# Expert loop: the final layer norm split into a sum step and a normalising step one turn later, on the Vector and Activation queues

A Trainium2 kernel in raw Bass, reviewed for correctness before it was run.

## The reference

~~~python
import jax, jax.numpy as jnp
from jax import lax
import numpy as np
D_MODEL = 1024
BATCH = 1
SEQ = 2048
DEPTH = 1
D_MIX = D_MODEL
D_POOL = D_MIX // 2
POOL_WINDOWS = (2, 4, 8, 16)
N_POOL_GROUPS = len(POOL_WINDOWS)
POOL_GROUP = D_POOL // N_POOL_GROUPS
D_CONV = D_MIX - D_POOL
CONV_WIDTH = 3
D_PROJ = D_POOL + 3 * D_CONV
N_EXPERTS = 16
N_EXPERT_GROUPS = 4
EXPERTS_PER_GROUP = N_EXPERTS // N_EXPERT_GROUPS
TOP_K = 2
D_EXPERT = D_MODEL // 2
EXPERT_BLOCK = 128
ALPHA = float((2 * DEPTH) ** 0.25)
BETA = float((8 * DEPTH) ** -0.25)
LN_EPS = 1e-5
kernel_name = "hybrid_pool_conv_grouped_moe_deepnorm"
def layer_norm(x, g, b):
    xf = x.astype(jnp.float32)
    mu = jnp.mean(xf, axis=-1, keepdims=True)
    xc = xf - mu
    var = jnp.mean(xc * xc, axis=-1, keepdims=True)
    return (xc * lax.rsqrt(var + LN_EPS) * g + b).astype(x.dtype)
def causal_multiscale_pool(v, pool_w, pool_scale):
    bsz, s, _ = v.shape
    vf = v.astype(jnp.float32)
    csum = jnp.cumsum(vf, axis=1)
    n_avail = jnp.arange(1, s + 1, dtype=jnp.float32)
    outs = []
    for g, win in enumerate(POOL_WINDOWS):
        sl = slice(g * POOL_GROUP, (g + 1) * POOL_GROUP)
        cg = csum[..., sl]
        prev = jnp.pad(cg, ((0, 0), (win, 0), (0, 0)))[:, :s]
        mean = (cg - prev) / jnp.minimum(n_avail, float(win))[None, :, None]
        outs.append(mean - vf[..., sl])
    pooled = jnp.stack(outs, axis=2).astype(v.dtype)
    mixed = jnp.einsum("bsgc,gcd->bsgd", pooled, pool_w).reshape(bsz, s, D_POOL)
    return mixed * pool_scale
def gated_short_conv(gate_b, gate_c, u, conv_w, conv_b):
    z = gate_c * u
    y = lax.conv_general_dilated(
        z, conv_w[:, None, :], window_strides=(1,), padding=[(CONV_WIDTH - 1, 0)],
        dimension_numbers=("NWC", "WIO", "NWC"), feature_group_count=D_CONV)
    return gate_b * (y + conv_b)
def hybrid_mixer(h, w_in, pool_w, pool_scale, conv_w, conv_b, w_out):
    proj = h @ w_in
    v = proj[..., :D_POOL]
    gb = proj[..., D_POOL:D_POOL + D_CONV]
    gc = proj[..., D_POOL + D_CONV:D_POOL + 2 * D_CONV]
    u = proj[..., D_POOL + 2 * D_CONV:]
    pool_out = causal_multiscale_pool(v, pool_w, pool_scale)
    conv_out = gated_short_conv(gb, gc, u, conv_w, conv_b)
    return jnp.concatenate([pool_out, conv_out], axis=-1) @ w_out
def grouped_moe(x, w_router, router_bias, w1, w3, w2):
    t, d = x.shape
    probs = jax.nn.softmax((x @ w_router).astype(jnp.float32), axis=-1)
    sel = probs + router_bias.astype(jnp.float32)
    grp_score = lax.top_k(sel.reshape(t, N_EXPERT_GROUPS, EXPERTS_PER_GROUP), 2)[0].sum(-1)
    gidx = jnp.argmax(grp_score, axis=-1)
    gmask = jnp.arange(N_EXPERT_GROUPS)[None, :] == gidx[:, None]
    emask = jnp.repeat(gmask, EXPERTS_PER_GROUP, axis=1)
    _, eidx = lax.top_k(jnp.where(emask, sel, -jnp.inf), TOP_K)
    gate = jnp.take_along_axis(probs, eidx, axis=-1)
    gate = gate / jnp.sum(gate, axis=-1, keepdims=True)
    m = t * TOP_K
    flat_e = eidx.reshape(m).astype(jnp.int32)
    flat_tok = jnp.arange(m, dtype=jnp.int32) // TOP_K
    order = jnp.argsort(flat_e, stable=True)
    e_sorted = flat_e[order]
    counts = jnp.bincount(flat_e, length=N_EXPERTS)
    starts = jnp.cumsum(counts) - counts
    padded = ((counts + EXPERT_BLOCK - 1) // EXPERT_BLOCK) * EXPERT_BLOCK
    pend = jnp.cumsum(padded)
    pstarts = pend - padded
    rank = jnp.arange(m, dtype=jnp.int32) - starts[e_sorted]
    dest_sorted = (pstarts[e_sorted] + rank).astype(jnp.int32)
    dest = jnp.zeros((m,), jnp.int32).at[order].set(dest_sorted)
    n_rows = ((m + EXPERT_BLOCK - 1) // EXPERT_BLOCK + N_EXPERTS) * EXPERT_BLOCK
    n_blocks = n_rows // EXPERT_BLOCK
    xbuf = jnp.zeros((n_rows, d), x.dtype).at[dest].set(x[flat_tok])
    blk_start = jnp.arange(n_blocks, dtype=jnp.int32) * EXPERT_BLOCK
    blk_e = jnp.minimum(jnp.searchsorted(pend, blk_start, side="right"), N_EXPERTS - 1)
    def expert_block(args):
        xb, e = args
        hid = jax.nn.silu(xb @ w1[e]) * (xb @ w3[e])
        return hid @ w2[e]
    ybuf = lax.map(expert_block, (xbuf.reshape(n_blocks, EXPERT_BLOCK, d), blk_e))
    ybuf = ybuf.reshape(n_rows, d)
    y = ybuf[dest].reshape(t, TOP_K, d) * gate[..., None].astype(x.dtype)
    return jnp.sum(y, axis=1)
def setup_inputs(seed: int = 0) -> dict:
    key = jax.random.key(seed)
    ks = jax.random.split(key, 20)
    f32 = jnp.float32
    nrm = lambda k, shape: jax.random.normal(k, shape, f32)
    return {
        "x": nrm(ks[0], (BATCH, SEQ, D_MODEL)),
        "ln_in_g": 1.0 + 0.02 * nrm(ks[1], (D_MODEL,)),
        "ln_in_b": 0.02 * nrm(ks[2], (D_MODEL,)),
        "w_in": nrm(ks[3], (DEPTH, D_MODEL, D_PROJ)) * D_MODEL ** -0.5,
        "pool_w": nrm(ks[4], (DEPTH, N_POOL_GROUPS, POOL_GROUP, POOL_GROUP)) * POOL_GROUP ** -0.5,
        "pool_scale": 1.0 + 0.1 * nrm(ks[5], (DEPTH, D_POOL)),
        "conv_w": nrm(ks[6], (DEPTH, CONV_WIDTH, D_CONV)) * CONV_WIDTH ** -0.5,
        "conv_b": 0.02 * nrm(ks[7], (DEPTH, D_CONV)),
        "w_out": nrm(ks[8], (DEPTH, D_MIX, D_MODEL)) * (D_MIX ** -0.5 * BETA),
        "ln1_g": 1.0 + 0.02 * nrm(ks[9], (DEPTH, D_MODEL)),
        "ln1_b": 0.02 * nrm(ks[10], (DEPTH, D_MODEL)),
        "w_router": nrm(ks[11], (D_MODEL, N_EXPERTS)) * D_MODEL ** -0.5,
        "router_bias": 0.01 * nrm(ks[12], (N_EXPERTS,)),
        "exp_w1": nrm(ks[13], (DEPTH, N_EXPERTS, D_MODEL, D_EXPERT)) * D_MODEL ** -0.5,
        "exp_w3": nrm(ks[14], (DEPTH, N_EXPERTS, D_MODEL, D_EXPERT)) * D_MODEL ** -0.5,
        "exp_w2": nrm(ks[15], (DEPTH, N_EXPERTS, D_EXPERT, D_MODEL)) * (D_EXPERT ** -0.5 * BETA),
        "ln2_g": 1.0 + 0.02 * nrm(ks[16], (DEPTH, D_MODEL)),
        "ln2_b": 0.02 * nrm(ks[17], (DEPTH, D_MODEL)),
    }
def reference(x, ln_in_g, ln_in_b, w_in, pool_w, pool_scale, conv_w, conv_b, w_out,
              ln1_g, ln1_b, w_router, router_bias, exp_w1, exp_w3, exp_w2, ln2_g, ln2_b):
    bsz, s, d = x.shape
    h = layer_norm(x, ln_in_g, ln_in_b)
    for l in range(DEPTH):
        mix = hybrid_mixer(h, w_in[l], pool_w[l], pool_scale[l], conv_w[l], conv_b[l], w_out[l])
        h = layer_norm(ALPHA * h + mix, ln1_g[l], ln1_b[l])
        ffn = grouped_moe(h.reshape(bsz * s, d), w_router, router_bias,
                          exp_w1[l], exp_w3[l], exp_w2[l]).reshape(bsz, s, d)
        h = layer_norm(ALPHA * h + ffn, ln2_g[l], ln2_b[l])
    return h
_drawn_inputs = setup_inputs
def setup_inputs(seed=0):
    import zlib
    import numpy as np
    out = dict(_drawn_inputs(seed))
    spreads = {}
    factors = {}
    for name, (base, spread) in spreads.items():
        noise = np.random.default_rng([zlib.crc32(name.encode()), seed]).standard_normal(out[name].shape)
        drawn = base * np.exp(spread * noise) if base else spread * noise
        out[name] = __import__('jax').numpy.asarray(drawn.astype(out[name].dtype))
    for name, factor in factors.items():
        out[name] = (out[name] * factor).astype(out[name].dtype)
    return out
~~~

## The kernel before

This version passed the check below.

Parts that the change does not touch are left out, as marked.

~~~python
from contextlib import ExitStack
import numpy as np
import concourse.bass as bass
import concourse.mybir as mybir
F32 = mybir.dt.float32
F32R = mybir.dt.float32r
I32 = mybir.dt.int32
U32 = mybir.dt.uint32
ACT = mybir.ActivationFunctionType
ALU = mybir.AluOpType
AX = mybir.AxisListType
P = 128
SEQ = 2048
D = 1024
KT = D // P
CHUNK = 512
NCH = SEQ // CHUNK
TPC = CHUNK // P
NT = SEQ // P
WINDOWS = (2, 4, 8, 16)
NG = len(WINDOWS)
HIST = 16
CONV_W = 3
NE = 16
NEG = 4
EPG = NE // NEG
DE = 512
FT = DE // P
ALPHA = float(2.0 ** 0.25)
EPS = 1e-5
UNIT = 2048
RING = 8
RING1 = 4
CU = 12
EU = 6
MU = NCH * CU
NB = 48
NBP = NB + 1
HOT_T = NT // 2
LAST = 4096.0
BIG = 1.0e30
DVE_PER_CHUNK = 62
ALIGN = 128
PHASE = 512
class Chain:
# ... lines 46 to 57 left out
    def leave(self, turns):
        assert self.n - self.at == self.per, (self.n - self.at, self.per)
        self.turn, self.n = None, self.at + turns * self.per
def carry(eng, sem):
    eng.sem_inc(sem, 1)
def build(nc, x, ln_in_g, ln_in_b, w_in, pool_w, pool_scale, conv_w, conv_b, w_out, ln1_g, ln1_b,
          w_router, router_bias, exp_w1, exp_w3, exp_w2, ln2_g, ln2_b, out):
    h0_dram = nc.dram_tensor("h0_scratch", (SEQ, D), F32).ap()
    h1_dram = nc.dram_tensor("h1_scratch", (SEQ, D), F32).ap()
    sum_dram = nc.dram_tensor("sum_scratch", (SEQ, D), F32).ap()
# ... lines 68 to 73 left out
    with ExitStack() as ctx:
        def sb(name, shape, dt=F32):
            return ctx.enter_context(nc.sbuf_tensor(name, shape, dt))
        def sem(name):
            return ctx.enter_context(nc.semaphore(name))
# ... lines 79 to 95 left out
        table = sb("table", [P, 2, NBP], I32)
        nblocks = sb("nblocks", [P, 3], I32)
        half = sb("half", [P, 1])
        ARENA = 15488
# ... lines 100 to 102 left out
        LOW = ARENA - (EU - 2) * UNIT
        class Place:
            def __init__(self, at=arena_at, end=arena_at + 4 * LOW):
                self.at, self.end = at, end
            def __call__(self, name, shape, dt=F32):
                size = 4 * int(np.prod(shape[1:]))
                step = ALIGN if size >= 512 else 32
                self.at = (self.at + step - 1) // step * step
                t = nc.alloc_sbuf_tensor_at(name, shape, dt, offset=self.at)
                self.at += 4 * int(np.prod(shape[1:]))
                assert self.at <= self.end, (name, self.at - self.end)
                return t
# ... lines 115 to 143 left out
        NTE = [P, NT, NE]
# ... lines 145 to 218 left out
        acc = [ctx.enter_context(nc.psum_tensor(f"acc{i}", [P, 512], F32)) for i in range(4)]
        aux = ctx.enter_context(nc.psum_tensor("aux", [P, 512], F32))
        tp = [ctx.enter_context(nc.psum_tensor(f"tp{i}", [P, 4, P], F32)) for i in range(2)]
        logits = ctx.enter_context(nc.psum_tensor("logits", [P, 512], F32))
# ... lines 223 to 268 left out
        s_pool_c = sem("pool_chain")
        s_dve_past = sem("dve_past")
        s_pool_past = sem("pool_past")
        s_act_past = sem("act_past")
# ... lines 273 to 308 left out
        s_fn = sem("final_normed")
        s_fo = sem("final_rows")
        s_store = sem("stored")
        block = ctx.enter_context(nc.Block())
        def bc(ap, n=P):
            return ap.rearrange("(a d) -> a d", a=1).to_broadcast([n, ap.shape[0]])
        N_CONST = 7
# ... lines 316 to 364 left out
        def _(pe):
# ... lines 366 to 395 left out
            def tr_tile(c, t):
                pe.wait_ge(s_h, c * TPC + t + 1)
                if not (isinstance(c, int) and c == 0 and t < 2):
                    pe.wait_ge(s_trlo, (c * TPC + t) * 2)
                if t == 0 and not (isinstance(c, int) and c <= 1):
                    pe.wait_ge(s_h1tc, (c - 1) * TPC * 2)
                transpose_tile(hres[:, t, :] if isinstance(c, int) and c == 0 else hrow[:, t % 2, :], s_tr,
                               first_banks[t] if isinstance(c, int) and c == 0 else tp)
            def pool_map(c, g):
                if isinstance(c, int) and c == 0 and g == 0:
                    pe.wait_ge(s_pw, 2)
                    pe.wait_ge(s_const, 16 * N_CONST)
                pe.wait_ge(s_polo, c * NG + g + 1)
                if not (isinstance(c, int) and c == 0 and g == 0):
                    pe.wait_ge(s_mix, (c * NG + g) * 2)
                three(aux[:], pw_hi[:, g, :], pw_lo[:, g, :], mix_v[0][:, g, :], mix_v[1][:, g, :], True, True)\
# ... lines 412 to 424 left out
            LAST = NCH - 1
# ... lines 426 to 528 left out
            def x_tile(b):
                pe.wait_ge(s_gat, b * 16 + 16)
                if not (isinstance(b, int) and b == 0):
                    pe.wait_ge(s_xtlo, b * 2)
                transpose_tile(xg[:], s_xt)
# ... lines 534 to 552 left out
            def hid_tile(b):
                pe.wait_ge(s_hid, b + 1)
                if not (isinstance(b, int) and b == 0):
                    pe.wait_ge(s_htlo, b)
                for q in range(FT):
                    mm = nc.tensor.transpose(aux[:, q * P:(q + 1) * P], hid[:, q * P:(q + 1) * P], ident[:])
                mm.then_inc(s_htr, 1)
            pe.wait_ge(s_tab, 1)
            nb = pe.value_load(nblocks[0:1, 0:1], min_val=NE, max_val=NB)
            pe.sem_inc(s_w2, 1)
            x_tile(0)
# ... lines 564 to 568 left out
            with pe.Fori(1, nb) as b:
                e_of = pe.value_load(table[0:1, 0, bass.ds(b, 1)], min_val=0, max_val=NE - 1)
                pe.wait_ge(s_xtlo, b * 2 + 2)
                pe.wait_ge(s_silu, b)
# ... lines 573 to 575 left out
                x_tile(b + 1)
                pe_of = pe.value_load(table[0:1, 0, bass.ds(b - 1, 1)], min_val=0, max_val=NE - 1)
                pe.wait_ge(s_htlo, b)
                pe.wait_ge(s_y, b)
# ... lines 580 to 585 left out
        def _(act):
# ... lines 587 to 592 left out
            def unit_ahead(c, j, last):
# ... lines 594 to 597 left out
                landed = (c * (CU // 2) + (ja // 2) + 1) * 32
                if not (isinstance(c, int) and c == 0 and j == 0):
                    if j == 0:
                        act.wait_ge(s_out, c * 2 * TPC)
# ... lines 602 to 609 left out
            def tr_hi(c, t):
                for b in range(2):
                    act.wait_ge(s_tr, (c * TPC + t) * 2 + b + 1)
                    bank = first_banks[t] if isinstance(c, int) and c == 0 else tp
                    nc.scalar.copy(ht_v[0][:, 4 * b:4 * b + 4, t * P:(t + 1) * P], bank[b][:]).then_inc(s_trhi, 1)
            def pool_mix_hi(c, g):
# ... lines 616 to 662 left out
                            act.wait_ge(s_cv, c * NG + g)
                        act.wait_ge(s_sec[1], c * NG + g + 1)
                        nc.scalar.copy(zext[:, 2:], acc[1][:]).then_inc(s_free[1], 1)
                    if j < 8 and j % 2 == 1:
                        if g > 0:
                            pool_mix_hi(c, g - 1)
                        act.wait_ge(s_z, c * NG + g + 1)
                        if not (first and g == 0):
                            act.wait_ge(s_mix, (c * NG + g) * 2 - 1)
                        nc.scalar.activation(cacc[:], zext[:, 2:], ACT.Identity, scale=cw[:, 2, g:g + 1],
                                             bias=cb[:, g:g + 1]).then_inc(s_zt, 1)
                        act.wait_ge(s_sec[2], c * NG + g + 1)
                        if not (first and g == 0):
                            act.wait_ge(s_pool, c * NG + g)
                        nc.scalar.copy(vext[:, HIST:], acc[2][:]).then_inc(s_free[2], 1)
                        act.wait_ge(s_pool, c * NG + g + 1)
                        nc.scalar.copy(mix_v[0][:, g, :], sum_a[:, HIST:]).then_inc(s_pohi, 1)
                    if last and j == 9:
                        act.wait_ge(s_used, c * 2 + 1)
                        split_hi_expert(0, 0)
                    if last and j == 10:
                        act.wait_ge(s_out, c * 2 * TPC + TPC)
                        split_hi_expert(0, 1)
                        act.wait_ge(s_sec[3], NCH * NG)
                        split_hi_expert(0, 4)
                    if j == 8:
                        conv_mix_hi(c, 3)
                        if not last:
                            tr_hi(c + 1, 0)
                    if 9 <= j and not last:
                        tr_hi(c + 1, j - 8)
            for t in range(TPC):
                tr_hi(0, t)
                if t < 2:
                    split_hi(t, 32, t)
                if t == 1:
                    load_consts()
            split_hi(0, 64, 2)
            chunk(0, True, False)
            with act.Fori(1, NCH - 1) as c:
                chunk(c, False, False)
            chunk(NCH - 1, False, True)
            act.wait_ge(s_out, NCH * 2 * TPC)
            for t in range(TPC):
                if t >= 2:
                    split_hi_expert(0, t)
                for b in range(2):
                    act.wait_ge(s_h1t, ((NCH - 1) * TPC + t) * 2 + b + 1)
                    if t >= 2:
                        act.wait_ge(s_log, (NCH - 1) * TPC + t - 1)
                    nc.scalar.copy((h1t, h1t_b)[t % 2][:, 4 * b:4 * b + 4, :], last_banks[t % 2][b][:])\
                        .then_inc(s_h1tc, 1)
            alpha_h1(NCH - 1, 0)
            act.wait_ge(s_ex, 1)
            nc.scalar.activation(prob[:], t_a[:], ACT.Exp).then_inc(s_exd, 1)
            for t in range(1, TPC):
                alpha_h1(NCH - 1, t)
            split_hi_expert(0, EU - 1)
            act.wait_ge(s_tab, 1)
            nb = act.value_load(nblocks[0:1, 0:1], min_val=NE, max_val=NB)
            def x_hi(b):
                for h in range(2):
                    act.wait_ge(s_xt, b * 2 + h + 1)
                    nc.scalar.copy(xt_hi[:, 4 * h:4 * h + 4, :], tp[h][:]).then_inc(s_xthi, 1)
            def hid_hi(b):
                act.wait_ge(s_htr, b + 1)
                nc.scalar.copy(ht_hi[:], aux[:].rearrange("p (k t) -> p k t", t=P)).then_inc(s_hthi, 1)
            def silu(b):
                act.wait_ge(s_w1, b + 1)
                if not (isinstance(b, int) and b == 0):
                    act.wait_ge(s_hid, b)
                nc.scalar.activation(act_a[:], acc[0][:], ACT.Silu).then_inc(s_silu, 1)
            def final_scale(b):
                act.wait_ge(s_fr, b + 1)
                act.wait_ge(s_fm, b + 1)
                nc.scalar.mul(nrow[:], nrow[:], frstd[:]).then_inc(s_fn, 1)
            def units_hi(ex, w):
                for j in (2 * w, 2 * w + 1):
                    split_hi_expert(ex, j)
            def turn(b, first):
                e_of = act.value_load(table[0:1, 0, bass.ds(b, 1)], min_val=0, max_val=NE - 1)
                ends = act.value_load(table[0:1, 1, bass.ds(b, 1)], min_val=0, max_val=1)
                if not first:
                    ended = act.value_load(table[0:1, 1, bass.ds(b - 1, 1)], min_val=0, max_val=1)
                    hid_hi(b - 1)
                if not (isinstance(b, int) and b < 2):
                    final_scale(b - 2)
                silu(b)
                with act.If(ends > 0):
                    units_hi(e_of + 1, 0)
                act.wait_ge(s_w3, b + 1)
                x_hi(b + 1)
                with act.If(ends > 0):
                    units_hi(e_of + 1, 1)
                if not first:
                    act.wait_ge(s_w2, b + 1)
                    carry(act, s_act_past)
                    with act.If(ended > 0):
                        units_hi(e_of, 2)
            x_hi(0)
            act.wait_ge(s_plist, 1)
            act.dma_start(g_2[:], bc(ln2_g[0])).then_inc(s_fg, 16)
            act.dma_start(b_2[:], bc(ln2_b[0])).then_inc(s_fg, 16)
            turn(0, True)
            turn(1, False)
            with act.Fori(2, nb) as b:
                turn(b, False)
            hid_hi(nb - 1)
            final_scale(act.value_load(nblocks[0:1, 2:3], min_val=NE - 2, max_val=NB - 2))
            final_scale(act.value_load(nblocks[0:1, 1:2], min_val=NE - 1, max_val=NB - 1))
        @block.vector
        def _(dve):
            ch = Chain(dve, s_dve)
            V = nc.vector
            def split_lo(slot_in, count, slot):
                dve.wait_ge(s_hi, count)
                hi, lo = (a[:, slot:slot + 1, :] for a in (ring_hi, ring_lo))
                V.tensor_tensor(lo, staged(slot_in), hi.bitcast(F32), ALU.subtract).then_inc(s_lo, 1)
            def unit_ahead(c, j, last):
                ja = j + RING1 - 1
                if ja >= CU and last:
                    return
                split_lo(ja % 2, c * CU + ja + 1, ja % RING1)
            def norm_stats(rows):
                V.bn_stats(stats[:, 0, :], rows[:, 0:512])
                ch.link(V.bn_stats(stats[:, 1, :], rows[:, 512:1024]))
                carry(dve, s_dve_past)
                ch.link(V.bn_aggr(mv[:], stats[:].rearrange("p a b -> p (a b)")))
                V.tensor_scalar(vareps[:], mv[:, 1:2], EPS, None, ALU.add).then_inc(s_ve, 1)
            def norm_rows(n, rows, g, b, done):
                ch.link(V.scalar_tensor_tensor(out=rows, in0=rows, scalar=mv[:, 0:1], in1=g, op0=ALU.subtract, op1=ALU.mult))
                dve.wait_ge(s_rstd, n + 1)
                V.scalar_tensor_tensor(out=rows, in0=rows, scalar=rstd[:], in1=b, op0=ALU.mult, op1=ALU.add).then_inc(done, 1)
            def ln_h(c, t, n):
                if isinstance(c, int) and c == 0:
                    rows = hres[:, t, :]
                    dve.wait_ge(s_x0[t], 16)
                else:
                    rows = hrow[:, t % 2, :]
                    dve.wait_ge(s_x[t % 2], ((c - 1) * 2 + t // 2 + 1) * 16)
                norm_stats(rows)
                if isinstance(c, int) and c == 0 and t == 0:
                    dve.wait_ge(s_gin, 32)
                if isinstance(c, int) and c == 0 and t == 2:
                    tr_lo(0, 1)
                norm_rows(n, rows, g_in[:], b_in[:], s_h)
            def ln_h1(c, t, n):
                rows = hres[:, t, :]
                dve.wait_ge(s_res, c * 2 * TPC + TPC + t + 1)
                norm_stats(rows)
                norm_rows(n, rows, g_1[:], b_1[:], s_h1)
            def tr_lo(c, t):
                for b in range(2):
                    dve.wait_ge(s_trhi, (c * TPC + t) * 2 + b + 1)
                    cols = (slice(None), slice(4 * b, 4 * b + 4), slice(t * P, (t + 1) * P))
                    bank = first_banks[t] if isinstance(c, int) and c == 0 else tp
                    V.tensor_tensor(ht_v[1][cols], bank[b][:], ht_v[0][cols].bitcast(F32), ALU.subtract)\
                        .then_inc(s_trlo, 1)
            def z_rows(c, g):
                dve.wait_ge(s_sec[0], c * NG + g + 1)
                dve.wait_ge(s_free[1], c * NG + g + 1)
                ch.mark(V.tensor_copy(zext[:, 0:2], zhist[:, g, :]))
                V.tensor_tensor(zext[:, 2:], zext[:, 2:], acc[0][:], ALU.mult).then_inc(s_z, 1)
                dve.wait_ge(s_z, c * NG + g + 1)
                V.tensor_copy(zhist[:, g, :], zext[:, CHUNK:]).then_inc(s_free[0], 1)
            def pool_rows(c, g):
                w = WINDOWS[g]
                n = HIST + CHUNK
                dve.wait_ge(s_free[2], c * NG + g + 1)
                if not (isinstance(c, int) and c == 0 and g == 0):
                    dve.wait_ge(s_pohi, c * NG + g)
                ch.link(V.tensor_copy(vext[:, 0:HIST], vhist[:, g, :]))
                src, k = vext, 1
                bufs = [sum_b, sum_a]
                levels = w.bit_length() - 1
                if levels % 2 == 0:
# ... lines 839 to 871 left out
            def residual(c, n, t):
                if n == 0:
                    if isinstance(c, int) and c == 0:
                        dve.wait_ge(s_h, t + 1)
                    else:
# ... lines 877 to 1031 left out
            tt(gates[:, 1, :], row_b[:], row_c[:], ALU.mult)
            dve.wait_ge(s_pre, 1)
            before, count = (acc[i][:, 0:NT * NE].rearrange("p (t e) -> p t e", e=NE) for i in range(2))
            ch.link(V.tensor_copy(by_e[:], count.rearrange("p t e -> p e t")))
            ch.link(V.tensor_tensor_scan(*(a[:].rearrange("p e t -> p (e t)") for a in (sums, carries, by_e)), 0.0,
                                         ALU.mult, ALU.add))
            upto = sums[:].rearrange("p e t -> p t e")
            ch.mark(V.tensor_copy(cnt[:], sums[:, :, NT - 1]))
            tt(t_a[:], upto, by_e[:].rearrange("p e t -> p t e"), ALU.subtract)
            tt(t_a[:], t_a[:], before, ALU.add)
            tt(over[:], cnt[:].unsqueeze(2).to_broadcast([P, NE, NE]),
               iota_k[:].unsqueeze(1).to_broadcast([P, NE, NE]), ALU.is_gt)
            red(nblk[:], over[:], ALU.add)
            ch.link(V.tensor_scalar(nblk[:], nblk[:], 1.0, None, ALU.max))
            ch.link(V.tensor_tensor_scan(end[:], ones[:, 0:NE], nblk[:], 0.0, ALU.mult, ALU.add))
            tt(start[:], end[:], nblk[:], ALU.subtract)
            ch.link(V.tensor_scalar(cnt[:], start[:], float(P), None, ALU.mult))
            tt(t_a[:], t_a[:], cnt[:].unsqueeze(1).to_broadcast(NTE), ALU.add)
            tt(t_b[:], t_a[:], oh1[:], ALU.mult)
            tt(t_c[:], t_a[:], oh2[:], ALU.mult)
            red(slot_f[:, 0, :], t_b[:], ALU.add)
            red(slot_f[:, 1, :], t_c[:], ALU.add)
            ch.link(V.tensor_copy(slot_i[:], slot_f[:]))
            ch.link(V.tensor_scalar(blk_i[:], slot_i[:], 7, None, ALU.logical_shift_right))
            ch.link(V.tensor_scalar(rem_i[:], slot_i[:], P - 1, None, ALU.bitwise_and))
            ch.link(V.tensor_copy(blk_f[:], blk_i[:]))
            ch.link(V.tensor_copy(rem_f[:], rem_i[:]))
            for t in range(TPC):
                dve.wait_ge(s_ahout[t], 16 * NCH)
            HOTB, HOTR = [P, NT, NBP], [P, HOT_T, P]
            for k in range(2):
                def per_tile(a, shape):
                    return a.unsqueeze(2).to_broadcast(shape)
                tt(eq_b, iota_b[:, 0:NBP].unsqueeze(1).to_broadcast(HOTB), per_tile(blk_f[:, k, :], HOTB), ALU.is_equal)
                V.tensor_tensor(hot_b[:, k, :, 0, :], eq_b, per_tile(dest[:, k, :], HOTB), ALU.mult)
                ch.mark(V.tensor_tensor(hot_b[:, k, :, 1, :], eq_b, per_tile(gates[:, k, :], HOTB), ALU.mult))
                for i in range(NT // HOT_T):
                    ts = slice(i * HOT_T, (i + 1) * HOT_T)
                    V.tensor_tensor(hot_r[:, k, ts, :], iota_p[:].unsqueeze(1).to_broadcast(HOTR),
                                    per_tile(rem_f[:, k, ts], HOTR), ALU.is_equal).then_inc(s_hot, 1)
                ch.need(ch.n)
            B3 = [P, NBP + 1, NE]
            tt(tb_a[:], end[:].unsqueeze(1).to_broadcast(B3), iota_b[:].unsqueeze(2).to_broadcast(B3), ALU.is_le)
            red(f_e[:], tb_a[:], ALU.add)
            ch.link(V.tensor_scalar(f_e[:], f_e[:], float(NE - 1), None, ALU.min))
            ch.mark(V.tensor_copy(table[:, 0, :], f_e[:, 0:NBP]))
            tt(f_next[:], f_e[:, 0:NBP], f_e[:, 1:], ALU.not_equal)
            ch.link(V.tensor_copy(table[:, 1, :], f_next[:]))
            first_expert_lo(EU - 1)
            dve.wait_ge(s_lst, 1)
            v = acc[2][:, 0:NBP]
            ch.link(V.tensor_scalar(f_t[:], v, LAST - 1.0, None, ALU.add))
            ch.link(V.tensor_scalar(token[:].bitcast(I32), f_t[:], int(LAST) - 1, None, ALU.bitwise_and))
            ch.link(V.tensor_copy(gate[:], acc[2][:, NBP:2 * NBP]))
            ch.link(V.tensor_copy(nblocks[:, 0:1], end[:, NE - 1:NE]))
            ch.link(V.tensor_scalar(nblocks[:, 1:2], end[:, NE - 1:NE], -1.0, None, ALU.add))
            V.tensor_scalar(nblocks[:, 2:3], end[:, NE - 1:NE], -2.0, None, ALU.add).then_inc(s_tab, 1)
            V.tensor_scalar(put_last[:].bitcast(I32), f_t[:], 2 * int(LAST) - 1, None, ALU.bitwise_and)
            ch.link(V.tensor_scalar(f_u[:], v, 2 * LAST - 1.0, None, ALU.add))
            V.tensor_scalar(put_first[:].bitcast(I32), f_u[:], 2 * int(LAST) - 1, None, ALU.bitwise_and).then_inc(s_plist, 1)
            dve.wait_ge(s_tab, 1)
            nb = dve.value_load(nblocks[0:1, 0:1], min_val=NE, max_val=NB)
            def x_lo(b):
                for h in range(2):
                    dve.wait_ge(s_xthi, b * 2 + h + 1)
                    V.tensor_tensor(xt_lo[:, 4 * h:4 * h + 4, :], tp[h][:], xt_hi[:, 4 * h:4 * h + 4, :].bitcast(F32),
                                    ALU.subtract).then_inc(s_xtlo, 1)
            def hid_rows(b):
                dve.wait_ge(s_silu, b + 1)
                dve.wait_ge(s_w3, b + 1)
                if not (isinstance(b, int) and b == 0):
                    dve.wait_ge(s_htr, b)
                col = gate[:, bass.ds(b, 1)]
                V.scalar_tensor_tensor(out=hid[:], in0=act_a[:], scalar=col, in1=acc[1][:], op0=ALU.mult,
                                       op1=ALU.mult).then_inc(s_hid, 1)
            def hid_lo(b):
                dve.wait_ge(s_hthi, b + 1)
                V.tensor_tensor(ht_lo[:], aux[:].rearrange("p (k t) -> p k t", t=P), ht_hi[:].bitcast(F32),
                                ALU.subtract).then_inc(s_htlo, 1)
            def units_lo(ex, w):
                for h in range(2):
                    j = 2 * w + h
                    dve.wait_ge(s_ehi[w], ex * 2 + h + 1)
                    V.tensor_tensor(ring_lo[:, j:j + 1, :], staged(j), ring_hi[:, j:j + 1, :].bitcast(F32),
                                    ALU.subtract).then_inc(s_elo[w], 1)
            def final_rows(b):
                at0 = isinstance(b, int) and b == 0
                dve.wait_ge(s_sgat, b * 16 + 16)
                if not at0:
                    dve.wait_ge(s_put, b * 16)
                dve.wait_ge(s_w2, b + 2)
                for n in range(2):
                    cols = slice(n * 512, (n + 1) * 512)
                    ins = V.tensor_tensor(rrow[:, cols], srow[:, cols], acc[2 + n][:], ALU.add)
                ins.then_inc(s_y, 1)
                dve.wait_ge(s_y, b + 2)
                V.bn_stats(fstats[:, 0, :], rrow[:, 0:512])
                V.bn_stats(fstats[:, 1, :], rrow[:, 512:1024]).then_inc(s_fst, 1)
                dve.wait_ge(s_fst, b * 2 + 1)
                carry(dve, s_dve_past)
                V.bn_aggr(fmv[:], fstats[:].rearrange("p a b -> p (a b)")).then_inc(s_fst, 1)
                if not at0:
                    dve.wait_ge(s_fr, b)
                dve.wait_ge(s_fst, b * 2 + 2)
                V.tensor_scalar(fve[:], fmv[:, 1:2], EPS, None, ALU.add).then_inc(s_fve, 1)
                if at0:
                    dve.wait_ge(s_fg, 32)
                else:
                    dve.wait_ge(s_store, b * 16)
                V.scalar_tensor_tensor(out=nrow[:], in0=rrow[:], scalar=fmv[:, 0:1], in1=g_2[:],
                                       op0=ALU.subtract, op1=ALU.mult).then_inc(s_fm, 1)
            def turn(b, first):
                e_of = dve.value_load(table[0:1, 0, bass.ds(b, 1)], min_val=0, max_val=NE - 1)
                ends = dve.value_load(table[0:1, 1, bass.ds(b, 1)], min_val=0, max_val=1)
                if not first:
                    ended = dve.value_load(table[0:1, 1, bass.ds(b - 1, 1)], min_val=0, max_val=1)
                    hid_lo(b - 1)
                with dve.If(ends > 0):
                    units_lo(e_of + 1, 0)
                hid_rows(b)
                x_lo(b + 1)
                with dve.If(ends > 0):
                    units_lo(e_of + 1, 1)
                if not first:
                    final_rows(b - 1)
                    with dve.If(ended > 0):
                        units_lo(e_of, 2)
            x_lo(0)
            dve.wait_ge(s_elo[2], 2)
            turn(0, True)
            turn(1, False)
            with dve.Fori(2, nb) as b:
                turn(b, False)
            hid_lo(nb - 1)
            final_rows(dve.value_load(nblocks[0:1, 1:2], min_val=NE - 1, max_val=NB - 1))
        @block.gpsimd
        def _(pool):
            G = nc.gpsimd
            ch = Chain(pool, s_pool_c)
            ch.link(G.memset(half[:], -0.5))
            ch.link(G.memset(ident[:], 0.0))
            G.affine_select(out=ident[:], in_=ident[:], compare_op=ALU.not_equal, fill=1.0, base=0,
                            pattern=[[-1, P]], channel_multiplier=1).then_inc(s_cset, 1)
            G.memset(vhist[:], 0.0)
            G.memset(zhist[:], 0.0)
            G.iota(edge[:], pattern=[[0, NG], [1, HIST]], base=1, channel_multiplier=0,
                   allow_small_or_imprecise_dtypes=True).then_inc(s_cset, 1)
            def inv_root(n):
                pool.wait_ge(s_ve, n + 1)
                G.tensor_tensor(rstd[:], vareps[:], half[:], ALU.pow).then_inc(s_rstd, 1)
            def tile_rows(c, t):
                return bass.ds((c * TPC + t) * P, P)
            def h_norm(c, t, n):
                inv_root(n)
                pool.wait_ge(s_h, c * TPC + t + 1)
                carry(pool, s_pool_past)
                pool.dma_start(h0_dram[tile_rows(c, t), :], hrow[:, t % 2, :]).then_inc(s_h0out[t], 16)
            def x_load(c, t):
                if t >= 2:
                    pool.wait_ge(s_tr, (c * TPC + t - 1) * 2)
                    pool.wait_ge(s_h0out[t - 2], c * 16)
                elif not (isinstance(c, int) and c == 1):
                    pool.wait_ge(s_tr, (c * TPC + t - 1) * 2)
                    pool.wait_ge(s_h0out[t + 2], (c - 1) * 16)
                carry(pool, s_pool_past)
                pool.dma_start(hrow[:, t % 2, :], x_rows[tile_rows(c, t), :]).then_inc(s_x[t % 2], 16)
            def h1_norm(c, t, n):
                inv_root(n)
                pool.wait_ge(s_h1, c * TPC + t + 1)
                carry(pool, s_pool_past)
                pool.dma_start(h1_dram[tile_rows(c, t), :], hres[:, t, :]).then_inc(s_h1out[t], 16)
            def chunk(c, first, last):
                n = TPC if first else (c - 1) * 8 + 2 * TPC
                if not last:
                    x_load(c + 1, 0)
                    x_load(c + 1, 1)
                if not first:
                    for t in range(TPC):
                        h1_norm(c - 1, t, n)
                        n = n + 1
                if not last:
                    h_norm(c + 1, 0, n)
                    h_norm(c + 1, 1, n + 1)
                    x_load(c + 1, 2)
                    x_load(c + 1, 3)
                    h_norm(c + 1, 2, n + 2)
                    h_norm(c + 1, 3, n + 3)
            for t in range(TPC):
                inv_root(t)
            chunk(0, True, False)
            with pool.Fori(1, NCH - 1) as c:
                chunk(c, False, False)
            chunk(NCH - 1, False, True)
            for t in range(TPC):
                h1_norm(NCH - 1, t, 8 * NCH - TPC + t)
            pool.wait_ge(s_out, NCH * 2 * TPC)
            pool.dma_start(bias_bc[:], bc(router_bias)).then_inc(s_rin, 16)
            G.iota(iota_e[:], pattern=[[1, NE]], base=0, channel_multiplier=0, allow_small_or_imprecise_dtypes=True)
            G.iota(iota_k[:], pattern=[[P, NE]], base=0, channel_multiplier=0, allow_small_or_imprecise_dtypes=True)
            a = ch.mark(G.memset(upper[:], 1.0))
            G.memset(ones[:], 1.0).then_inc(s_rset, 1)
            ch.need(a)
            G.affine_select(out=upper[:], in_=upper[:], compare_op=ALU.is_gt, fill=0.0, base=0,
                            pattern=[[1, P]], channel_multiplier=-1).then_inc(s_rset, 1)
            G.iota(iota_p[:], pattern=[[1, P]], base=0, channel_multiplier=0, allow_small_or_imprecise_dtypes=True)
            G.iota(iota_b[:], pattern=[[1, NBP + 1]], base=0, channel_multiplier=0,
                   allow_small_or_imprecise_dtypes=True).then_inc(s_rset, 1)
            G.iota(carries[:], pattern=[[0, NE], [1, NT]], base=0, channel_multiplier=0,
                   allow_small_or_imprecise_dtypes=True).then_inc(s_rset, 1)
            pool.wait_ge(s_rset, 4)
            G.tensor_scalar(carries[:], carries[:], 1.0, None, ALU.min).then_inc(s_rset, 1)
            G.iota(dest[:], pattern=[[int(LAST), 2], [P, NT]], base=1, channel_multiplier=1,
                   allow_small_or_imprecise_dtypes=True).then_inc(s_rset, 1)
            pool.wait_ge(s_lst, 1)
            G.memset(xg[:], 0.0).then_inc(s_zero, 1)
            pool.wait_ge(s_tab, 1)
            nb = pool.value_load(nblocks[0:1, 0:1], min_val=NE, max_val=NB)
            def gather(b):
                G.tensor_copy(gat_now[:], token[:, bass.ds(b, 1)]).then_inc(s_gn, 1)
                pool.wait_ge(s_gn, b + 1)
                carry(pool, s_pool_past)
                G.indirect_dma_start(xg[:], None, h1_dram, bass.IndirectOffsetOnAxis(ap=gat_now[:, 0:1], axis=0),
                                     bounds_check=SEQ - 1, oob_is_err=False).then_inc(s_gat, 16)
            def gather_sums(b):
                G.tensor_copy(sum_now[:], token[:, bass.ds(b, 1)]).then_inc(s_sn, 1)
                pool.wait_ge(s_sn, b + 1)
                pool.wait_ge(s_y, b + 1)
                if not (isinstance(b, int) and b < 2):
                    pool.wait_ge(s_put, b * 16 - 16)
                carry(pool, s_pool_past)
                G.indirect_dma_start(srow[:], None, sum_dram, bass.IndirectOffsetOnAxis(ap=sum_now[:, 0:1], axis=0),
                                     bounds_check=SEQ - 1, oob_is_err=False).then_inc(s_sgat, 16)
            def put_sums(b):
                if not (isinstance(b, int) and b == 0):
                    pool.wait_ge(s_put, b * 16)
                G.tensor_copy(put_now[:], put_first[:, bass.ds(b, 1)]).then_inc(s_pn, 1)
                pool.wait_ge(s_pn, b + 1)
                pool.wait_ge(s_y, b + 2)
                carry(pool, s_pool_past)
                G.indirect_dma_start(sum_dram, bass.IndirectOffsetOnAxis(ap=put_now[:, 0:1], axis=0), rrow[:], None,
                                     bounds_check=SEQ - 1, oob_is_err=False).then_inc(s_put, 16)
# ... lines 1273 to 1275 left out
            def final_put(b):
                if not (isinstance(b, int) and b == 0):
                    pool.wait_ge(s_store, b * 16)
                G.tensor_copy(out_now[:], put_last[:, bass.ds(b, 1)]).then_inc(s_on, 1)
# ... lines 1280 to 1282 left out
                pool.wait_ge(s_fo, b + 1)
                carry(pool, s_pool_past)
                G.indirect_dma_start(out_rows, bass.IndirectOffsetOnAxis(ap=out_now[:, 0:1], axis=0), nrow[:], None,
                                     bounds_check=SEQ - 1, oob_is_err=False).then_inc(s_store, 16)
# ... lines 1287 to 1306 left out
            next_rows(0)
            nb1 = pool.value_load(nblocks[0:1, 1:2], min_val=NE - 1, max_val=NB - 1)
            nb2 = pool.value_load(nblocks[0:1, 2:3], min_val=NE - 2, max_val=NB - 2)
            next_rows(1)
            block_end(0, True)
            with pool.Fori(2, nb1) as b:
                next_rows(b)
                block_end(b - 1, True)
            block_end(nb2, True)
            block_end(nb1, False)
            pool.wait_ge(s_gat, nb * 16 + 16)
            pool.wait_ge(s_put, nb * 16)
            pool.wait_ge(s_store, nb * 16)
_INS = ["x", "ln_in_g", "ln_in_b", "w_in", "pool_w", "pool_scale", "conv_w", "conv_b", "w_out", "ln1_g", "ln1_b",
        "w_router", "router_bias", "exp_w1", "exp_w3", "exp_w2", "ln2_g", "ln2_b"]
def kernel(**inputs):
# ... lines 1323 to 1326 left out
    for name in _INS:
        a = np.ascontiguousarray(inputs[name])
        arrays[f"in_{name}"] = a
        args.append(nc.dram_tensor(f"in_{name}", a.shape, mybir.dt.from_np(a.dtype), kind="ExternalInput").ap())
    out = nc.dram_tensor("out", (1, SEQ, D), F32, kind="ExternalOutput").ap()
# ... lines 1332 to 1335 left out
~~~

## The change

The last stage of each expert block is cut in two. `final_sums(b - 1)` adds the gathered partial sums to the w2 output, which releases the PSUM accumulators and the scatter early. `final_rows(b - 2)` then does the layer-norm statistics and first normalising pass at the head of the next turn, filling time in which the Vector engine would wait. On the Activation engine, `final_scale` moves behind `silu` and the first weight split, so that the matmul pipeline is served first.

~~~diff
--- before.py
+++ after.py
@@ -744,13 +744,13 @@
                 ends = act.value_load(table[0:1, 1, bass.ds(b, 1)], min_val=0, max_val=1)
                 if not first:
                     ended = act.value_load(table[0:1, 1, bass.ds(b - 1, 1)], min_val=0, max_val=1)
                     hid_hi(b - 1)
-                if not (isinstance(b, int) and b < 2):
-                    final_scale(b - 2)
                 silu(b)
                 with act.If(ends > 0):
                     units_hi(e_of + 1, 0)
+                if not (isinstance(b, int) and b < 2):
+                    final_scale(b - 2)
                 act.wait_ge(s_w3, b + 1)
                 x_hi(b + 1)
                 with act.If(ends > 0):
                     units_hi(e_of + 1, 1)
@@ -1113,9 +1113,9 @@
                     j = 2 * w + h
                     dve.wait_ge(s_ehi[w], ex * 2 + h + 1)
                     V.tensor_tensor(ring_lo[:, j:j + 1, :], staged(j), ring_hi[:, j:j + 1, :].bitcast(F32),
                                     ALU.subtract).then_inc(s_elo[w], 1)
-            def final_rows(b):
+            def final_sums(b):
                 at0 = isinstance(b, int) and b == 0
                 dve.wait_ge(s_sgat, b * 16 + 16)
                 if not at0:
                     dve.wait_ge(s_put, b * 16)
@@ -1123,9 +1123,12 @@
                 for n in range(2):
                     cols = slice(n * 512, (n + 1) * 512)
                     ins = V.tensor_tensor(rrow[:, cols], srow[:, cols], acc[2 + n][:], ALU.add)
                 ins.then_inc(s_y, 1)
+            def final_rows(b):
+                at0 = isinstance(b, int) and b == 0
                 dve.wait_ge(s_y, b + 2)
+                carry(dve, s_dve_past)
                 V.bn_stats(fstats[:, 0, :], rrow[:, 0:512])
                 V.bn_stats(fstats[:, 1, :], rrow[:, 512:1024]).then_inc(s_fst, 1)
                 dve.wait_ge(s_fst, b * 2 + 1)
                 carry(dve, s_dve_past)
@@ -1145,16 +1148,18 @@
                 ends = dve.value_load(table[0:1, 1, bass.ds(b, 1)], min_val=0, max_val=1)
                 if not first:
                     ended = dve.value_load(table[0:1, 1, bass.ds(b - 1, 1)], min_val=0, max_val=1)
                     hid_lo(b - 1)
+                if not (isinstance(b, int) and b < 2):
+                    final_rows(b - 2)
                 with dve.If(ends > 0):
                     units_lo(e_of + 1, 0)
                 hid_rows(b)
                 x_lo(b + 1)
                 with dve.If(ends > 0):
                     units_lo(e_of + 1, 1)
                 if not first:
-                    final_rows(b - 1)
+                    final_sums(b - 1)
                     with dve.If(ended > 0):
                         units_lo(e_of, 2)
             x_lo(0)
             dve.wait_ge(s_elo[2], 2)
@@ -1162,9 +1167,12 @@
             turn(1, False)
             with dve.Fori(2, nb) as b:
                 turn(b, False)
             hid_lo(nb - 1)
-            final_rows(dve.value_load(nblocks[0:1, 1:2], min_val=NE - 1, max_val=NB - 1))
+            nb1 = dve.value_load(nblocks[0:1, 1:2], min_val=NE - 1, max_val=NB - 1)
+            final_rows(dve.value_load(nblocks[0:1, 2:3], min_val=NE - 2, max_val=NB - 2))
+            final_sums(nb1)
+            final_rows(nb1)
         @block.gpsimd
         def _(pool):
             G = nc.gpsimd
             ch = Chain(pool, s_pool_c)
~~~

## The check

The check is the build for the chip, then a run in the instruction-level simulator with its race detector on. The run must end, and the outputs must be finite and agree with the reference within bounds. The ways it can end:

A. it passes
B. a data race: two accesses to the same memory (SBUF, PSUM or DRAM) that nothing orders, a PSUM bank conflict among them
C. a semaphore race: a wait that different increments can meet, or an increment or clear that is not ordered with a wait and can change what the wait sees
D. deadlock or hang: instructions wait on each other for ever, whether the build finds the cycle, the simulator stops, or the run times out
E. NaN or inf turns up in an output or on the way
F. wrong values: finite, but they differ from the reference by more than the check allows
G. a read of memory that was never written or still holds another tile's data, or an access out of bounds
H. the build refuses the kernel: no space, an operand or instruction that the hardware rules do not allow, or a check of the builder such as low-precision accumulation
I. the chip stops the program with an error

## The review, before the run

**Which block numbers are Python ints.** Several waits are chosen at trace time by `at0 = isinstance(b, int) and b == 0`, so the call sites matter.

- Before, `turn(1, False)` called `final_rows(b - 1)` with the literal 0. `at0` was true once, and that trace emitted `dve.wait_ge(s_fg, 32)`.
- After, `turn(0, True)` and `turn(1, False)` skip `final_rows` under `if not (isinstance(b, int) and b < 2)`.
- The remaining calls are `final_rows(b - 2)` inside `dve.Fori(2, nb)` and two calls on `value_load` results. All are runtime values.
- Block 0 is now normalised in loop trip b = 2 with a register expression. `at0` is false in every trace of `final_rows`.
- `final_sums(0)` is still called with an int from `turn(1, False)`, but it contains no `s_fg` wait.

For block 0 the other branch gives `wait_ge(s_fr, 0)` and `wait_ge(s_store, 0)`, which are harmless. The lost wait is not harmless.

**g_2 and b_2.** The Activation queue writes them: `act.dma_start(g_2[:], ...).then_inc(s_fg, 16)`, and likewise `b_2`. Together they bring `s_fg` to 32.

The Vector engine reads `g_2` in `V.scalar_tensor_tensor(out=nrow[:], in0=rrow[:], ..., in1=g_2[:]`. The only wait on `s_fg` in the shown code is the branch that is no longer emitted.

Other paths do not replace it. The Vector engine waits on `s_silu`, `s_hthi` and `s_xthi` from Activation instructions placed after the DMA issue. Those order the issue, not the landing. The Trainium skill's page "DMA: Bandwidth & Descriptors" says that only the full completion count shows the data has landed.

In simulated time the two loads probably land well before trip 2, so the values may be right. A race detector still sees a DMA write and a Vector read with no ordering edge. The `b_2` read, which the shown text omits, may have inherited its order through `s_fm` and `s_fn` from the same wait.

**rrow.** `final_sums(b-1)` writes it after `s_put` shows that scatter b-2 has read it. `final_rows` reads it after `wait_ge(s_y, b + 2)`. The overwrite comes after the normalising read in Vector order. Inside the loop it is also ordered by `s_fm`, `final_scale`, `x_hi(b + 1)` and `x_lo(b + 1)`. Safe.

**acc[2], acc[3] and srow.** `final_sums` keeps the waits on `s_sgat`, `s_put` and `s_w2`, and `s_y` is incremented once per block as before. The tensor engine's `wait_ge(s_y, b)` and the `gather_sums` wait keep their counts. Safe.

**fstats, fmv, fve.** There are two `s_fst` increments per block, with waits at 2b+1 and 2b+2. `fve` is rewritten only after `s_fr` reaches b. Safe.

**nrow.** It is rewritten after `s_store` reaches 16b, so the previous scatter is done. `final_scale` waits on `s_fr` and `s_fm`. Safe.

**Deadlock.** In turn b, Activation `final_scale(b-2)` needs Vector `final_rows(b-2)` from the head of the same turn and the Pool root. `final_rows(b-2)` needs the store of block b-3, whose scale ran in Activation turn b-1. `silu(b)` and the first split, now ahead of the scale, need w1 of block b and staged weights. The shown order `next_rows(b)` then `block_end(b - 1)` issues the gather for that input ahead of the blocking store. No cycle appears.

**Tail.** `hid_lo(nb-1)`, `final_rows(nb-2)`, `final_sums(nb-1)`, `final_rows(nb-1)` give nb sums and nb normalisations. This matches Activation's two trailing scales and Pool's two trailing `block_end` calls.

**Build and numerics.** The change adds one register load and one extra `carry` per block. The arithmetic is unchanged.

The place deserving the least trust is the `if at0: dve.wait_ge(s_fg, 32)` branch of `final_rows`, now unreachable. The remaining doubt is whether omitted lines wait on `s_fg` early enough to order the Vector read.

A 5%, B 87%, C 2%, D 2%, E 1%, F 1%, G 1%, H 1%, I 0%.

Forecast: B.

## The result

The version failed with a data race.

~~~text
RaceCondition: Single-core race (core 0)
READ(g_2_137) without proper synchronization with prior op WRITE(g_2_137) that updates ln2_in to 16, but this READ only waited on ln2_in >= 0. The prior op is SDMA packets on HWDGE queue of Activation (qActDynamicHW) engines 0,1,2,3,4,5,6,7,8,9,10,11,12,13,14,15 (#35 on engine 0).
Prior Instruction I-3947 : ACT DMACopy wait:S[put_lists]>=1 out=[dt.float32@g_2_137_set:[[1024, 128], [1, 1024]]] in=[dt.float32@in_ln2_g_set:[[0, 128], [1, 1024]]] queue=qActDynamicHW mode=Copy oob_is_err=True cce_op=AluOpType.bypass single_packet=False ant_dge_precooked=True  update:S[ln2_in]+=16
Current Instruction I-5778 : DVE TensorScalarPtr wait:S[stored]>=R[DVE_tmp_5775] out=[dt.float32@nrow_140_set:[[1024, 128], [1, 1024]]] in=[dt.float32@rrow_139_set:[[1024, 128], [1, 1024]], dt.float32@fmv_133_set:[[2, 128], [1, 1]], dt.float32@g_2_137_set:[[1024, 128], [1, 1024]]] op0=AluOpType.subtract reverse0=False op1=AluOpType.mult reverse1=False apply_transpose=False is_tensor_scalar_addr=False is_scalar_tensor_tensor=True is_tensor_tensor_scan=False negate_second_output=False  update:S[final_scaled]++1
~~~

## The repair

A later version passed the same check. Against the failing version:

~~~diff
--- before.py
+++ after.py
@@ -1113,18 +1113,19 @@
                     j = 2 * w + h
                     dve.wait_ge(s_ehi[w], ex * 2 + h + 1)
                     V.tensor_tensor(ring_lo[:, j:j + 1, :], staged(j), ring_hi[:, j:j + 1, :].bitcast(F32),
                                     ALU.subtract).then_inc(s_elo[w], 1)
             def final_sums(b):
                 at0 = isinstance(b, int) and b == 0
                 dve.wait_ge(s_sgat, b * 16 + 16)
                 if not at0:
                     dve.wait_ge(s_put, b * 16)
+                    dve.wait_ge(s_fm, b)
                 dve.wait_ge(s_w2, b + 2)
                 for n in range(2):
                     cols = slice(n * 512, (n + 1) * 512)
                     ins = V.tensor_tensor(rrow[:, cols], srow[:, cols], acc[2 + n][:], ALU.add)
                 ins.then_inc(s_y, 1)
             def final_rows(b):
                 at0 = isinstance(b, int) and b == 0
                 dve.wait_ge(s_y, b + 2)
                 carry(dve, s_dve_past)
@@ -1159,19 +1160,20 @@
                     units_lo(e_of + 1, 1)
                 if not first:
                     final_sums(b - 1)
                     with dve.If(ended > 0):
                         units_lo(e_of, 2)
             x_lo(0)
             dve.wait_ge(s_elo[2], 2)
             turn(0, True)
             turn(1, False)
-            with dve.Fori(2, nb) as b:
+            turn(2, False)
+            with dve.Fori(3, nb) as b:
                 turn(b, False)
             hid_lo(nb - 1)
             nb1 = dve.value_load(nblocks[0:1, 1:2], min_val=NE - 1, max_val=NB - 1)
             final_rows(dve.value_load(nblocks[0:1, 2:3], min_val=NE - 2, max_val=NB - 2))
             final_sums(nb1)
             final_rows(nb1)
         @block.gpsimd
         def _(pool):
             G = nc.gpsimd
~~~

## Which parts matter

Each of these was run through the same check:

- only the part of the repair at lines 1122 to 1122 (from `dve.wait_ge(s_w2, b + 2)`) of the failing version: failed with a data race, as before
- only the part of the repair at lines 1168 to 1168 (from `with dve.Fori(2, nb) as b:`) of the failing version: failed with a data race ("RaceCondition: Single-core race (core 0) / WRITE(rrow_139) without proper synchronization with prior op READ(rrow_139) which is DVE instruction #1200, but this WRITE is only synchronized with DVE instructions through #1199. / Prior Instruction I-5996 : DVE TensorScalarPtr wait:S[stored]>=R[DVE_tmp_5993] out=[dt.float32@nrow_140_set:[[1024, 128], [1, 1024]]] in=[dt.float32@rrow_139_set:[[1024, 128], [1, 1024]], dt.float32@fmv_133_set:[[2, 128], [1, 1]], dt.float32@g_2_137_set:[[1024, 128], [1, 1024]]] op0=AluOpType.subtract reverse0=False op1=AluOpType.mu")

## Why

**The fault.** The wait for the `ln2_g` and `ln2_b` loads is emitted only under a trace-time test in `final_rows`:

`if at0: dve.wait_ge(s_fg, 32)`, with `at0 = isinstance(b, int) and b == 0`.

Before the change, `turn(1, False)` called `final_rows(b - 1)` with the Python value 0, so the wait was emitted. It stood ahead of the first read of `g_2` on the Vector queue and covered all later reads.

After the change, `turn(0, True)` and `turn(1, False)` skip `final_rows` under `if not (isinstance(b, int) and b < 2)`. The literal 0 now reaches only `final_sums(0)`, which has no `s_fg` wait. Block 0 is normalised in trip b = 2 of `dve.Fori(2, nb)`, where `b - 2` is a runtime expression. The two tail calls also take runtime values, so no trace of `final_rows` contains the wait.

**How the message arises.** The Activation queue issues `act.dma_start(g_2[:], bc(ln2_g[0])).then_inc(s_fg, 16)`. The tool shows this as the DMACopy with `update:S[ln2_in]+=16`. The Vector read is the `scalar_tensor_tensor` into `nrow`, printed with `wait:S[stored]>=R[DVE_tmp_5775]`, which is the `else` branch. Nothing carries a completion of `ln2_in` to it, hence "this READ only waited on ln2_in >= 0".

**A second fault behind the first.** The tail runs `final_rows` for block nb-2 and then `final_sums(nb1)` directly. The last instruction of the former reads `rrow`; the first adds of the latter overwrite it. `final_sums` waits on `s_sgat`, `s_put` and `s_w2`, and none of these was found to cover that read.

Inside the loop the shown code does order it. `final_scale(b - 2)` waits on `s_fm` ahead of `x_hi(b + 1)` on the Activation queue. `x_lo(b + 1)` waits on `s_xthi` ahead of `final_sums(b - 1)`.

The tail has no such path. The message fits the tail: the write is synchronised through #1199 and the unsynchronised read is #1200. Its loop position is inferred, since the message prints none.

**What each part of the repair does.**

- `turn(2, False)` with `dve.Fori(3, nb)` calls `final_rows(0)` with a Python int. `at0` is true and the `s_fg` wait returns ahead of the first read. With this part alone the `g_2` message is gone and the `rrow` race is reported, so this part removes the reported fault.
- `dve.wait_ge(s_fm, b)` in `final_sums` removes the `rrow` race. When block b is summed, `final_rows(b - 1)` has already been issued and raises `s_fm` to b when it completes, so the wait is reachable. Alone it leaves the first failure as before.

Both parts are needed, and neither merely silences the check: each puts in a wait for the completion of the access concerned. An unconditional `dve.wait_ge(s_fg, 32)` in `final_rows` would restore the first order without unrolling (not run).

**Not settled.** The Activation order change, final scale after `silu` and the first split, stayed in the passing version and caused neither race. Whether the omitted `b_2` read was also unordered in the failing version is not shown. Why the version before the change had the `rrow` order is only partly visible: there `hid_lo(nb - 1)` stood between the last loop turn's `final_rows` and the tail's.

## On a chip

The missing `s_fg` wait could do harm on a chip, because a Vector read issued before the load lands would use stale bytes; the DMA page of the Trainium skill says only the full completion count shows that the data has landed. By trip b = 2 the load may usually be done, so the damage would depend on timing, and no run shows it. For the `rrow` overwrite behind an earlier read on the same engine, nothing shown says whether a chip would go wrong.

## The review in hindsight

The forecast and its cause were right. The deciding step was to ask, for each call of `final_rows`, whether its argument is a Python int or a runtime value, which showed that `at0` is false in every trace.

The `rrow` paragraph has a real flaw. It says "The overwrite comes after the normalising read in Vector order" and, after arguing only the loop, concludes "Safe." The chain through `s_fm`, `final_scale`, `x_hi(b + 1)` and `x_lo(b + 1)` does not exist in the tail, where `final_sums(nb1)` follows `final_rows` of block nb-2 directly.

The tail paragraph listed the calls and compared counts of sums and normalisations, but did not ask what orders the accesses to `rrow` between them. In effect Vector order was taken as enough there, although the kernel waits on its own semaphores elsewhere, as in `dve.wait_ge(s_y, b + 2)`. Reading the three waits of `final_sums` against the preceding read would have raised the question, though the code behind those waits is partly omitted. The run of the loop part alone reported that second race.

## What to carry to other kernels

When a step is moved to a later turn of a software pipeline, list every call of the moved function and mark which pass a Python int and which a runtime value. A one-time wait under an `isinstance(b, int)` test disappears silently if the literal call disappears.

When a function is split, check each buffer shared by the two halves in prologue, loop and tail separately. An order that the loop gets from work lying between the halves can be missing in the tail, and the race detector here rejected a same-engine overwrite of a read that no semaphore covered.
